# A change to a kernel

A Trainium2 kernel in Tile. Each change is traced through the code before it is run; then its result is given, and at the end why.

## The inputs

From the reference program:

~~~python
D_MODEL = 1024
BATCH = 1
SEQ = 256
DEPTH = 1
HEAD_DIM = 64
N_HEADS_NA = 8
N_HEADS_DIL = 8
D_NA = N_HEADS_NA * HEAD_DIM
D_DIL = N_HEADS_DIL * HEAD_DIM
D_MIX = D_NA + D_DIL
GRID_W = 64
NA_ROWS_MAX = 8
NA_COLS = 16
DIL_CONFIGS = ((128, 1), (512, 4), (2048, 16))
Q_BLOCK = 128
PEER_HEADS = 8
PEER_NKEYS = 128
PEER_N = PEER_NKEYS * PEER_NKEYS
PEER_DKEY = 256
PEER_TOPK = 16
PEER_TOKEN_BLOCK = 128
EPS = 1e-6
kernel_name = "hybrid_na_dilated_peer_block"
_drawn_inputs = setup_inputs
def setup_inputs(seed: int = 0) -> dict:
    key = jax.random.key(seed)
    ks = jax.random.split(key, 16)
    f32 = jnp.float32
    L, D = DEPTH, D_MODEL
    def nrm(k, shape, std):
        return jax.random.normal(k, shape, f32) * std
    return {
        "x": nrm(ks[0], (BATCH, SEQ, D), 1.0),
        "c": nrm(ks[1], (BATCH, D), 1.0),
        "ada_w": nrm(ks[2], (L, D, 6 * D), 0.5 * D ** -0.5),
        "ada_b": nrm(ks[3], (L, 6 * D), 0.01),
        "norm1_g": 1.0 + nrm(ks[4], (L, D), 0.02),
        "w_in": nrm(ks[5], (L, D, 3 * D_MIX), D ** -0.5),
        "na_rpb": nrm(ks[6], (L, N_HEADS_NA, 2 * NA_ROWS_MAX - 1, 2 * NA_COLS - 1), 0.1),
        "out_norm_na_g": 1.0 + nrm(ks[7], (L, D_NA), 0.02),
        "out_norm_dil_g": 1.0 + nrm(ks[8], (L, D_DIL), 0.02),
        "w_out": nrm(ks[9], (L, D_MIX, D), D_MIX ** -0.5),
        "norm2_g": 1.0 + nrm(ks[10], (L, D), 0.02),
        "peer_wq": nrm(ks[11], (L, D, PEER_HEADS * PEER_DKEY), D ** -0.5),
        "peer_subkeys": nrm(ks[12], (L, 2, PEER_NKEYS, PEER_DKEY // 2), (PEER_DKEY // 2) ** -0.5),
        "peer_u": nrm(ks[13], (L, PEER_N, D), D ** -0.5),
        "peer_v": nrm(ks[14], (L, PEER_N, D), 1.0),
        "final_g": 1.0 + nrm(ks[15], (D,), 0.02),
    }
def setup_inputs(seed=0):
    import zlib
    import numpy as np
    out = dict(_drawn_inputs(seed))
    spreads = {}
    factors = {'norm1_g': 4.169,
     'na_rpb': 2.865,
     'out_norm_na_g': 69.623,
     'out_norm_dil_g': 71.765,
     'final_g': 23.04,
     'norm2_g': 17.964}
    for name, (base, spread) in spreads.items():
        noise = np.random.default_rng([zlib.crc32(name.encode()), seed]).standard_normal(out[name].shape)
        drawn = base * np.exp(spread * noise) if base else spread * noise
        out[name] = __import__('jax').numpy.asarray(drawn.astype(out[name].dtype))
    for name, factor in factors.items():
        out[name] = (out[name] * factor).astype(out[name].dtype)
    return out
~~~

## The kernel

This version passes the check below.

~~~python
import numpy as np
from contextlib import ExitStack
import concourse.bass as bass
import concourse.tile as tile
from concourse import mybir
F32 = mybir.dt.float32
F32R = mybir.dt.float32r
I32 = mybir.dt.int32
U32 = mybir.dt.uint32
AF = mybir.ActivationFunctionType
OP = mybir.AluOpType
AX = mybir.AxisListType
D = 1024
S = 256
HD = 64
NH = 8
NKEY = 128
TOPK = 16
NEXP = NKEY * NKEY
EPS = 1e-6
BIG = 1e30
LOW = -3e38
AHEAD = 28
BESIDE = 38
LEAD = 1
LATE = 2
E2AT = 0
GATE2 = 90
ENDLEAD = 2
LAST = 3
GIB = 8
WI = 'bbbbbbbbbbbb'
LEADS = (0, 1, 2, 2, 2, 2, 2, 2)
WARM = (3, 1)
QC = 4
WO = "bbbbbbbb"
KX = 8
CP = (4, 4, 4, 4, 4, 4, 9, 9)
NPAIR = 2
PRE = 2
KW = "cbcbcbcc"
KV = "bccc"
HEADS = ((), (), (0,), (1,), (2,), (3,), (4, 5), (6, 7), (8, 9), (10, 11), (12, 13), (14, 15), (), (), (), ())
ADA = (1, 1, 0, 1, 1, 1, 1, 1, 1, 1, 1, 1, 1, 0, 0, 0)
NP = 4
NB = [TOPK // (a + 1) for a in range(TOPK)]
START = [sum(NB[:a]) for a in range(TOPK)]
NCAND = sum(NB)
C_C, C_ADAB, C_N1, C_N2, C_ON = 0, 8, 56, 64, 72
NCOLS = 80
def body(tc, xT, cols, ada, w_in, e2, w_out, wq, sk, u, v, fg, const, dil, out, dump=None):
    nc = tc.nc
    with ExitStack() as top:
        P0 = top.enter_context(tc.tile_pool(name="p0", bufs=1))
        UN = top.enter_context(tc.tile_pool(name="units", bufs=4))
        DR = top.enter_context(tc.tile_pool(name="dr", bufs=1, space=bass.MemoryType.DRAM))
        PM = top.enter_context(tc.tile_pool(name="pm", bufs=2, space=bass.MemoryType.PSUM))
        def dmp(name, ap):
            if dump is not None and name in dump:
                nc.gpsimd.dma_start(dump[name], ap)
        def load(src):
            t = UN.tile([128, 1024], F32, tag="raw", name="raw")
            nc.sync.dma_start(t, src)
            return t
        def split(raw, eng):
            hi = UN.tile([128, 1024], F32R, tag="hi", name="hi")
            nc.scalar.activation(hi, raw, AF.Copy)
            lo = UN.tile([128, 1024], F32R, tag="lo", name="lo")
            eng.tensor_tensor(lo, raw, hi.bitcast(F32), op=OP.subtract)
            return hi, lo
        order = []
        for i in range(4):
            order += [(w_in[0, 2 * i + j], KW[2 * i + j]) for j in range(2)]
            order.insert(len(order) - (i == 3), (w_in[0, 8 + i], KV[i]))
        rest = [w_in[1, 4 * w + i] for i in range(2) for w in range(2)]
        rest += [w_in[1, 8 + i] for i in range(4)]
        rest += [w_in[1, 4 * w + i] for i in range(2, 4) for w in range(2)]
        order += list(zip(rest, WI))
        order += [(w_out[g, i], WO[4 * g + i]) for g in range(2) for i in range(4)]
        order += [(wq[i], "c" if i < QC else "b") for i in range(16)]
        order += [(u[i], "b") for i in range(AHEAD + BESIDE)]
        order += [(v[i], "c") for i in range(AHEAD + BESIDE - 1)]
        for i in range(AHEAD + BESIDE - 1, NKEY - LAST):
            order += [(u[i + 1], "c"), (v[i], "c")]
        order += [(u[i], "c") for i in range(NKEY - LAST + 1, NKEY)]
        order += [(v[i], "c") for i in range(NKEY - LAST, NKEY)]
        ready = []
        taken = [0, 0]
        lead = [0]
        def unit():
            while len(ready) <= min(taken[0] + lead[0], len(order) - 1):
                src, kind = order[len(ready)]
                taken[1] += kind == "a"
                eng = nc.gpsimd if kind == "b" or kind == "a" and taken[1] % 2 else nc.vector
                ready.append(split(load(src), eng))
            taken[0] += 1
            return ready[taken[0] - 1]
        def mm3(ps, wh, wl, ah, al, first, last):
            nc.tensor.matmul(ps, wh, ah, start=first, stop=False)
            nc.tensor.matmul(ps, wh, al, start=False, stop=False)
            return nc.tensor.matmul(ps, wl, ah, start=False, stop=last)
        def mmT(ps, hl, act):
            h = hl[0].rearrange("p (k c) -> p k c", k=8)
            l = hl[1].rearrange("p (k c) -> p k c", k=8)
            for k in range(8):
                ins = mm3(ps, h[:, k, :], l[:, k, :], act[0][:, k, :], act[1][:, k, :], k == 0, k == 7)
            return ins
        col = P0.tile([128, NCOLS], F32)
        nc.sync.dma_start(col, cols)
        cst = P0.tile([128, 320], F32)
        ident, iota, mask = cst[:, 0:128], cst[:, 128:256], cst[:, 256:320]
        ones = P0.tile([128, 128], F32)
        nc.vector.memset(ones, 1.0)
        eps = P0.tile([128, 1], F32)
        nc.vector.memset(eps, EPS)
        half = P0.tile([128, 2], F32)
        nc.vector.memset(half, -0.5)
        mod = P0.tile([128, 6, 8], F32)
        def act_tiles(name):
            return tuple(P0.tile([128, 8, S], F32R, tag="h" + x, name=name + x) for x in "hl")
        x1d = DR.tile([2, 128, D], F32)
        g2d = DR.tile([8, 128], F32)
        sild = DR.tile([1, D], F32)
        iT = P0.tile([128, S], F32)
        jT = P0.tile([128, S], F32)
        gT = P0.tile([128, S], F32)
        def rstd(m, pool):
            r = pool.tile([128, 2], F32, name="rs", bufs=2)
            rstd.ins = nc.gpsimd.tensor_tensor(r, m, half, op=OP.pow).ins
            return r
        pre2 = top.enter_context(ExitStack())
        with ExitStack() as pre:
            PP = pre.enter_context(tc.tile_pool(name="pp", bufs=2, space=bass.MemoryType.PSUM))
            A = ExitStack()
            PA = A.enter_context(tc.tile_pool(name="pa", bufs=1))
            x_s = PA.tile([128, 8, S], F32)
            sq = PA.tile([128, 8, S], F32, tag="xd", name="sq1")
            zero = PA.tile([128, 512], F32, tag="xt", name="zero", bufs=2)
            nc.gpsimd.memset(zero, 0.0)
            nc.sync.dma_start(cst, const)
            sil = PA.tile([128, 8], F32)
            nc.scalar.activation(sil, col[:, C_C:C_C + 8], AF.Exp, scale=-1.0)
            nc.vector.tensor_scalar(sil, sil, 1.0, None, op0=OP.add)
            nc.vector.reciprocal(sil, sil)
            nc.vector.tensor_mul(sil, sil, col[:, C_C:C_C + 8])
            dg8 = PA.tile([128, 8, 128], F32, tag="e2s", name="dg8")
            nc.vector.tensor_tensor(dg8, ident[:, None, :].to_broadcast([128, 8, 128]), sil[:, :, None].to_broadcast([128, 8, 128]),
                                    op=OP.mult)
            silb = PA.tile([128, D], F32)
            for i in range(2):
                ps = PP.tile([128, 512], F32, tag="acc", name="silp")
                nc.tensor.matmul(ps, ones, dg8[:, 4 * i:4 * i + 4, :].rearrange("p k c -> p (k c)"), start=True, stop=True)
                nc.scalar.activation(silb[:, i * 512:(i + 1) * 512], ps, AF.Copy)
            nc.gpsimd.dma_start(sild, silb[0:1, :])
            gain0 = {s: PA.tile([128, 8], F32, name=f"gain0{s}") for s in (1, 4)}
            gain = {s: PA.tile([128, 8], F32, name=f"gain{s}") for s in (1, 4)}
            for s in gain0:
                nc.vector.tensor_scalar(gain0[s], col[:, C_ADAB + 8 * s:C_ADAB + 8 * s + 8], 1.0, None, op0=OP.add)
            def block_sum(s, k, raw):
                m = mod[:, s, k:k + 1]
                init = 0.0 if s in gain else col[:, C_ADAB + 8 * s + k:C_ADAB + 8 * s + k + 1]
                nc.vector.tensor_tensor_reduce(raw, raw, silb, 1.0, init, OP.mult, OP.add, m)
                if s in gain:
                    c = (C_N1 if s == 1 else C_N2) + k
                    nc.vector.tensor_scalar(gain[s][:, k:k + 1], m, gain0[s][:, k:k + 1], col[:, c:c + 1], op0=OP.add, op1=OP.mult)
            def load_pair(b, step, tag, n):
                raw = PA.tile([128, 2, D], F32, tag=tag, name="araw", bufs=n)
                nc.sync.dma_start(raw, bass.AP(tensor=ada.tensor, offset=ada.offset + b * 128 * D,
                                               ap=[[D, 128], [step * 128 * D, 2], [1, D]]))
                return raw
            raws = {}
            def load_first(k):
                raws[k] = load_pair(k, 8, *(("pair", NPAIR), ("pair", NPAIR), ("oTh", 1), ("oTl", 1), ("e2s", 1))[k % 5])
            def ada_unit(s, k):
                raw = load_pair(8 * s + 2 * k, 1, "pair", NPAIR)
                for i in range(2):
                    block_sum(s, 2 * k + i, raw[:, i, :])
            def warm(n):
                for i in range(n):
                    ps = PP.tile([128, 512], F32, tag="PT", name="warm")
                    nc.tensor.matmul(ps, ones, silb[:, 0:512], start=True, stop=True)
            def x1_square(b):
                t = PA.tile([128, S], F32, tag="p", name="xsq", bufs=NP)
                nc.scalar.activation(t, x_s[:, b, :], AF.Square)
                if b == 0:
                    x1_square.sum = t
                elif b < 7:
                    nc.vector.tensor_add(x1_square.sum, x1_square.sum, t)
                return t
            def x1_copy(b0):
                for T in range(2):
                    tp = PP.tile([128, 512], F32, tag="PT", name="xp")
                    for b in range(4):
                        nc.tensor.transpose(tp[:, b * 128:(b + 1) * 128], x_s[:, b0 + b, T * 128:(T + 1) * 128], ident)
                    xt = PA.tile([128, 512], F32, tag="xt", name="xt", bufs=2)
                    nc.scalar.activation(xt, tp, AF.Copy)
                    nc.scalar.dma_start(x1d[T, :, b0 * 128:(b0 + 4) * 128], xt)
            def spread(r, pool, tag):
                dg = PA.tile([128, 2, 128], F32, tag="dg", name="dg")
                ps = pool.tile([128, 512], F32, tag=tag, name="rps")
                nc.vector.tensor_tensor(dg, ident[:, None, :].to_broadcast([128, 2, 128]), r[:, :, None].to_broadcast([128, 2, 128]),
                                        op=OP.mult)
                nc.tensor.matmul(ps[:, :S], ones, dg.rearrange("p t c -> p (t c)"), start=True, stop=True)
                return ps[:, :S]
            def mean_sq(ssq, n):
                m = PA.tile([128, 2], F32, name="ms", bufs=2)
                for T in range(2):
                    nc.scalar.activation(m[:, T:T + 1], ssq[T], AF.Identity, scale=1.0 / n, bias=eps)
                return m
            def normed(rb, k, eng):
                eng.tensor_mul(xr[:, k, :], x_s[:, k, :], rb)
            def modulate(g, sh, dst, k, dve, eng):
                gk, b = g[:, k:k + 1], mod[:, sh, k:k + 1]
                t = PA.tile([128, S], F32, tag="t8", name="t8", bufs=4)
                hi = dst[0][:, k, :]
                nc.scalar.activation(hi, xr[:, k, :], AF.Identity, scale=gk, bias=b)
                if dve:
                    nc.vector.tensor_scalar(t, xr[:, k, :], gk, b, op0=OP.mult, op1=OP.add)
                else:
                    nc.scalar.activation(t, xr[:, k, :], AF.Identity, scale=gk, bias=b)
                eng.tensor_tensor(dst[1][:, k, :], t, hi.bitcast(F32), op=OP.subtract)
            xv = xT.rearrange("p (k t) -> p k t", k=8)
            for i in range(2):
                nc.sync.dma_start(x_s[:, 4 * i:4 * i + 4, :], xv[:, 4 * i:4 * i + 4, :])
            for k in range(PRE):
                load_first(k)
            qkp = [(PM if i < 2 else PP).tile([128, 512], F32, tag="mm" if i < 2 else "PT", name="qkp") for i in range(4)]
            for t in qkp:
                nc.tensor.matmul(t, ones, zero, start=True, stop=False)
            for i in range(2):
                nc.scalar.activation(sq[:, 4 * i:4 * i + 4, :], x_s[:, 4 * i:4 * i + 4, :], AF.Square)
                nc.vector.tensor_add(sq[:, 4 * i:4 * i + 2, :], sq[:, 4 * i:4 * i + 2, :], sq[:, 4 * i + 2:4 * i + 4, :])
            nc.vector.tensor_add(sq[:, 0:2, :], sq[:, 0:2, :], sq[:, 4:6, :])
            ssq = PP.tile([128, 256], F32, tag="S", name="ssq")
            for T in range(2):
                for i in range(2):
                    nc.tensor.matmul(ssq[:, T:T + 1], sq[:, i, T * 128:(T + 1) * 128], ones[:, 0:1], start=i == 0, stop=i == 1)
            rb = PA.tile([128, S], F32)
            nc.scalar.activation(rb, spread(rstd(mean_sq([ssq[:, T:T + 1] for T in range(2)], D), PA), PP, "acc"), AF.Copy)
            xr = PA.tile([128, 8, S], F32, tag="xd", name="xr1")
            h1 = act_tiles("h1")
            q_s = [PA.tile([128, 4, S], F32, name=f"q{g}") for g in range(2)]
            k_s = [PA.tile([128, 4, S], F32, name=f"k{g}") for g in range(2)]
            v_s = [PA.tile([128, 2, 512], F32, name=f"v{g}") for g in range(2)]
            ada_left = [(s, k) for s in (2, 3, 4) for k in range(4)]
            def more_ada():
                if ada_left:
                    ada_unit(*ada_left.pop(0))
            def qk_out(g, which, b, ps):
                if which == 0:
                    nc.scalar.activation(q_s[g][:, b, :], ps, AF.Copy, scale=-HD ** -0.5)
                elif g == 0:
                    nc.vector.tensor_copy(k_s[g][:, b, :], ps)
                else:
                    nc.scalar.activation(k_s[g][:, b, :], ps, AF.Copy)
            def qk_unit(g, which, b):
                hl = unit()
                ps = PM.tile([128, 512], F32, tag="mm", name="ps")
                mmT(ps[:, :S], hl, h1)
                qk_out(g, which, b, ps[:, :S])
            def qk_slice(k, hl):
                for c in range(8):
                    if c == CP[k]:
                        next_block(k + 2)
                    cs = slice(c * 128, (c + 1) * 128)
                    ps = qkp[c // 2][:, c % 2 * S:(c % 2 + 1) * S]
                    for w, a in ((0, 0), (0, 1), (1, 0)):
                        nc.tensor.matmul(ps, hl[w][:, cs], h1[a][:, k, :], start=False, stop=k == 7 and c % 2 == 1 and w == 1)
            vps = {}
            def v_unit(g, b):
                hl = unit()
                if b == 0:
                    vps[g] = [(PM if g else PP).tile([128, 512], F32, tag="mm" if g else "acc", name="vps") for _ in range(2)]
                for kk in range(2):
                    for T in range(2):
                        a = [h1[x][:, 2 * b + kk, T * 128:(T + 1) * 128] for x in range(2)]
                        w = [hl[x][:, kk * 512:(kk + 1) * 512] for x in range(2)]
                        mm3(vps[g][T], a[0], a[1], w[0], w[1], b == 0 and kk == 0, b == 3 and kk == 1)
                if b == 3:
                    nc.scalar.activation(v_s[g][:, 0, :], vps[g][0], AF.Copy)
                    nc.vector.tensor_copy(v_s[g][:, 1, :], vps[g][1])
            osb = {}
            probs = {}
            def att_scores(g, h):
                o = (h % 2) * 64
                ri = PA.tile([128, 2], F32, tag="ri", name="ri", bufs=4)
                ps = []
                for T in range(2):
                    sp = PP.tile([128, 256], F32, tag="S", name="sp")
                    nc.tensor.matmul(sp, q_s[g][o:o + 64, h // 2, T * 128:(T + 1) * 128], k_s[g][o:o + 64, h // 2, :],
                                     start=True, stop=True)
                    if g == 0:
                        bias = e2s[:, h, 2 - 2 * T:6 - 2 * T, :].rearrange("p s k -> p (s k)")
                    else:
                        bias = dls[:, h, 128 - 128 * T:384 - 128 * T]
                    st = PA.tile([128, 256], F32, tag="st", name="st", bufs=3)
                    mn = PA.tile([128, 1], F32, tag="mn", name="mn", bufs=4)
                    nc.vector.tensor_tensor_reduce(st, sp, bias, 1.0, 3e38, OP.add, OP.min, mn)
                    p = PA.tile([128, 256], F32, tag="p", name="p", bufs=NP)
                    nc.scalar.activation(p, st, AF.Exp, scale=-1.0, bias=mn, accum_out=ri[:, T:T + 1])
                    ps.append(p)
                probs[g, h] = ps, ri
            def att_turn(g, h):
                ps, ri = probs[g, h]
                pT = PP.tile([128, 2, 2, 128], F32, tag="PT", name="pTp")
                for T in range(2):
                    for b in range(2):
                        nc.tensor.transpose(pT[:, b, T, :], ps[T][:, b * 128:(b + 1) * 128], ident)
                pts = PA.tile([128, 2, 2, 128], F32, tag="pts", name="pts", bufs=2)
                nc.scalar.activation(pts, pT, AF.Copy)
                nc.vector.reciprocal(ri, ri)
                probs[g, h] = pts, ri
            def att_values(g, h):
                pts, ri = probs.pop((g, h))
                if h == 0:
                    osb[g] = PA.tile([128, 2, 512], F32, name=f"os{g}")
                op = PP.tile([128, 2, HD], F32, tag="acc", name="op")
                for T in range(2):
                    for b in range(2):
                        nc.tensor.matmul(op[:, T, :], pts[:, b, T, :], v_s[g][:, b, h * HD:(h + 1) * HD],
                                         start=b == 0, stop=b == 1)
                nc.vector.tensor_tensor(osb[g][:, :, h * HD:(h + 1) * HD], op, ri[:, :, None].to_broadcast([128, 2, HD]),
                                        op=OP.mult)
            oT = (PA.tile([128, 8, S], F32R, tag="oTh", name="oTh"), PA.tile([128, 8, S], F32R, tag="oTl", name="oTl"))
            def att_block(g, b):
                tp = PP.tile([128, 512], F32, tag="PT", name="tp")
                for T in range(2):
                    nc.tensor.transpose(tp[:, T * 128:(T + 1) * 128], osb[g][:, T, b * 128:(b + 1) * 128], ident)
                gn = col[:, C_ON + 4 * g + b:C_ON + 4 * g + b + 1]
                hi = oT[0][:, 4 * g + b, :]
                nc.scalar.activation(hi, tp[:, :S], AF.Copy, scale=gn)
                nc.vector.scalar_tensor_tensor(oT[1][:, 4 * g + b, :], tp[:, :S], gn, hi.bitcast(F32),
                                               op0=OP.mult, op1=OP.subtract)
            rbs = {}
            def att_norm(g):
                sq = PA.tile([128, 2], F32, tag="osq", name="osq")
                scr = PA.tile([128, 512], F32, tag="scr", name="scr")
                for T in range(2):
                    nc.scalar.activation(scr, osb[g][:, T, :], AF.Square, accum_out=sq[:, T:T + 1])
                rbs[g] = PA.tile([128, S], F32, name=f"rb{g}")
                ps = spread(rstd(mean_sq([sq[:, T:T + 1] for T in range(2)], 512), PA), PP, "acc")
                nc.scalar.activation(rbs[g], ps, AF.Copy)
            def wo_unit(g, c2):
                hl = unit()
                hv = [t.rearrange("p (k c) -> p k c", k=4) for t in hl]
                for cc in range(2):
                    ps = PM.tile([128, 512], F32, tag="mm", name="ps")
                    for k in range(4):
                        mm3(ps[:, :S], hv[0][:, k, cc * 128:(cc + 1) * 128], hv[1][:, k, cc * 128:(cc + 1) * 128],
                            oT[0][:, 4 * g + k, :], oT[1][:, 4 * g + k, :], k == 0, k == 3)
                    b = 2 * c2 + cc
                    t = PA.tile([128, S], F32, tag="t8", name="yt", bufs=4)
                    nc.vector.tensor_mul(t, ps[:, :S], rbs[g])
                    nc.vector.scalar_tensor_tensor(x_s[:, b, :], t, mod[:, 2, b:b + 1], x_s[:, b, :],
                                                   op0=OP.mult, op1=OP.add)
            def next_block(k):
                for s in range(2):
                    block_sum(s, k, raws[k][:, s, :])
                normed(rb, k, nc.gpsimd if k < KX else nc.vector)
                modulate(gain[1], 0, h1, k, False, nc.gpsimd)
            next_block(0)
            next_block(1)
            for k in range(8):
                lead[0] = LEADS[k]
                hl = unit() if k < 7 else None
                if k + PRE < 8:
                    load_first(k + PRE)
                if k == 7:
                    v_unit(0, 3)
                    hl = unit()
                qk_slice(k, hl)
                if k % 2 and k < 7:
                    v_unit(0, k // 2)
            e2s = PA.tile([128, NH, 6, 64], F32, tag="e2s", name="e2s")
            e3 = e2s.rearrange("p h s k -> p (h s) k")
            lead[0] = LEAD
            for c in range(8):
                qk_out(0, c // 4, c % 4, qkp[c // 2][:, c % 2 * S:(c % 2 + 1) * S])
            dmp("h1", h1[0].bitcast(F32))
            steps = [lambda i=i, w=w: qk_unit(1, w, i) for i in range(2) for w in range(2)]
            steps += [lambda i=i: v_unit(1, i) for i in range(4)]
            steps += [lambda i=i, w=w: qk_unit(1, w, i) for i in range(2, 4) for w in range(2)]
            steps += [lambda i=i: wo_unit(0, i) for i in range(4)]
            queue = [h for hs in HEADS for h in hs]
            at = {h: i for i, hs in enumerate(HEADS) for h in hs}
            for i in range(len(steps)):
                if i == E2AT:
                    nc.sync.dma_start(e2s, e2.rearrange("p (h s k) -> p h s k", h=NH, s=6))
                steps[i]()
                for n in range(ADA[i]):
                    more_ada()
                if i == 1:
                    nc.vector.tensor_tensor(e3, mask[:, None, :].to_broadcast([128, NH * 6, 64]), e3, op=OP.subtract)
                for d, stage in ((0, att_scores), (1, att_turn), (2, att_values), (3, att_block)):
                    for h in queue:
                        if at[h] + d == i and (d < 3 or h % 2):
                            stage(h // 8, h % 8 if d < 3 else h % 8 // 2)
                            if d == 2 and h % 8 == 7:
                                att_norm(h // 8)
                            if d == 0 and h == 7:
                                dls = PA.tile([128, NH, 384], F32, tag="xd", name="dls")
                                nc.sync.dma_start(dls, dil.rearrange("p (h s) -> p h s", h=NH))
            att_block(1, 3)
            while ada_left:
                more_ada()
            dmp("oT", oT[0].bitcast(F32))
            for i in range(4):
                wo_unit(1, i)
                for b in (2 * i, 2 * i + 1):
                    last = x1_square(b)
                if i == 1:
                    x1_copy(0)
            ssq = [PP.tile([128, 512], F32, tag="acc", name="ssq2") for _ in range(2)]
            for n, t in enumerate((x1_square.sum, last)):
                for T in range(2):
                    nc.tensor.matmul(ssq[T][:, 0:1], t[:, T * 128:(T + 1) * 128], ones[:, 0:1], start=n == 0, stop=n == 1)
            m = mean_sq([ssq[T][:, 0:1] for T in range(2)], D)
            x1_copy(4)
            warm(WARM[0])
            dmp("x1T", x_s)
            rb = spread(rstd(m, PA), PP, "S")
            warm(WARM[1])
            h2 = act_tiles("h2")
            xr = PA.tile([128, 8, S], F32, tag="xd", name="xr2")
            for k in range(8):
                normed(rb, k, nc.vector)
                modulate(gain[4], 3, h2, k, True, nc.gpsimd if k % 2 else nc.vector)
            dmp("h2", h2[0].bitcast(F32))
            A.close()
            GAP = top.enter_context(tc.tile_pool(name="gap", bufs=1))
            GA = GAP.tile([128, AHEAD, S], F32)
            WK = top.enter_context(tc.tile_pool(name="wk", bufs=2))
            mm_ins = {}
            def u_chunk(i):
                hl = unit()
                ps = PM.tile([128, 512], F32, tag="mm", name="ps")
                mm_ins[i] = mmT(ps[:, :S], hl, h2).ins
                return ps
            B = ExitStack()
            PB = B.enter_context(tc.tile_pool(name="pb", bufs=1))
            sks = PB.tile([128, 2, NKEY], F32)
            nc.sync.dma_start(sks, sk.rearrange("p (a n) -> p a n", a=2))
            tv = PB.tile([128, 2, 2, NH, TOPK], F32)
            ti = PB.tile([128, 2, 2, NH, TOPK], U32)
            tf = PB.tile([128, 2, 2, NH, TOPK], F32)
            def top16(vals, idx, src, scr):
                nc.vector.max(vals[:, 0:8], src)
                nc.vector.max_index(idx[:, 0:8], vals[:, 0:8], src)
                nc.vector.match_replace(scr, vals[:, 0:8], src, LOW)
                nc.vector.max(vals[:, 8:16], scr)
                nc.vector.max_index(idx[:, 8:16], vals[:, 8:16], scr)
            scores = {}
            qts = {}
            def q_unit(h, p):
                hl = unit()
                ps = PM.tile([128, 512], F32, tag="mm", name="ps")
                mmT(ps[:, :S], hl, h2)
                qts[h, p] = PB.tile([128, S], F32, tag="qt", name="qt", bufs=3)
                nc.scalar.activation(qts[h, p], ps[:, :S], AF.Copy)
            def score(h, p):
                qt = qts.pop((h, p))
                sp = PP.tile([128, 2, NKEY], F32, tag="S", name="scp")
                for T in range(2):
                    nc.tensor.matmul(sp[:, T, :], qt[:, T * 128:(T + 1) * 128], sks[:, p, :], start=True, stop=True)
                ss = PB.tile([128, 2, NKEY], F32, tag="ss", name="ss", bufs=16)
                nc.scalar.activation(ss, sp, AF.Copy)
                scores[h, p] = ss
            def best_keys(h):
                for p in range(2):
                    for T in range(2):
                        s2 = PB.tile([128, NKEY], F32, tag="s2", name="s2", bufs=2)
                        top16(tv[:, T, p, h, :], ti[:, T, p, h, :], scores[h, p][:, T, :], s2)
            cv = PB.tile([128, 2, NH, NCAND], F32)
            ci = PB.tile([128, 2, NH, NCAND], F32)
            bv = PB.tile([128, 2, NH, TOPK], F32)
            bi = PB.tile([128, 2, NH, TOPK], U32)
            bf = PB.tile([128, 2, NH, TOPK], F32)
            idf = PB.tile([128, 2, NH, TOPK], F32)
            def pairs(dst, t, T, hs, n):
                for a0, a1 in ((0, 1), (1, 2), (2, 3), (3, 4), (4, 5), (5, 8), (8, 16)):
                    nb = NB[a0]
                    w = a1 - a0
                    s0 = START[a0]
                    o = dst[:, T, hs, s0:s0 + w * nb].rearrange("p h (a b) -> p h a b", a=w)
                    nc.vector.tensor_tensor(o, t[:, T, 0, hs, a0:a1, None].to_broadcast([128, n, w, nb]),
                                            t[:, T, 1, hs, None, 0:nb].to_broadcast([128, n, w, nb]), op=OP.add)
            def candidates(h0, n):
                hs = slice(h0, h0 + n)
                for T in range(2):
                    nc.vector.tensor_scalar(tf[:, T, 0, hs, :], ti[:, T, 0, hs, :], float(NKEY), None, op0=OP.mult)
                    nc.vector.tensor_copy(tf[:, T, 1, hs, :], ti[:, T, 1, hs, :])
                    pairs(cv, tv, T, hs, n)
                    pairs(ci, tf, T, hs, n)
                    for h in range(h0, h0 + n):
                        s2 = PB.tile([128, NCAND], F32, tag="c2", name="c2", bufs=2)
                        top16(bv[:, T, h, :], bi[:, T, h, :], cv[:, T, h, :], s2)
                    nc.vector.tensor_copy(bf[:, T, hs, :], bi[:, T, hs, :])
                    for h in range(h0, h0 + n):
                        eq = PB.tile([128, TOPK, NCAND], F32, tag="eq", name="eq", bufs=2)
                        nc.vector.tensor_tensor(eq, bf[:, T, h, :, None].to_broadcast([128, TOPK, NCAND]),
                                                iota[:, None, 0:NCAND].to_broadcast([128, TOPK, NCAND]), op=OP.is_equal)
                        nc.vector.tensor_tensor(eq, eq, ci[:, T, h, None, :].to_broadcast([128, TOPK, NCAND]), op=OP.mult)
                        nc.vector.tensor_reduce(idf[:, T, h, :], eq, axis=AX.X, op=OP.add)
            def finish_routing(after):
                gt = PB.tile([128, 2, NH, TOPK], F32)
                gs = PB.tile([128, 2, NH], F32)
                nc.vector.tensor_tensor(gt, bv, bv[:, :, :, 0:1].to_broadcast([128, 2, NH, TOPK]), op=OP.subtract)
                with tc.issue_after(after):
                    nc.scalar.activation(gt, gt, AF.Exp)
                nc.vector.tensor_reduce(gs, gt, axis=AX.X, op=OP.add)
                nc.vector.reciprocal(gs, gs)
                nc.vector.tensor_tensor(gt, gt, gs[:, :, :, None].to_broadcast([128, 2, NH, TOPK]), op=OP.mult)
                idi = PB.tile([128, 2, 128], I32)
                nc.vector.tensor_copy(idi, idf.rearrange("p t h k -> p t (h k)"))
                ii = PB.tile([128, 2, 2, 128], I32)
                nc.vector.tensor_scalar(ii[:, 0], idi, 7, None, op0=OP.logical_shift_right)
                nc.vector.tensor_scalar(ii[:, 1], idi, 127, None, op0=OP.bitwise_and)
                fi = PB.tile([128, 2, 2, 128], F32)
                nc.vector.tensor_copy(fi, ii)
                for src, dst in ((fi[:, 0], iT), (fi[:, 1], jT), (gt.rearrange("p t h k -> p t (h k)"), gT)):
                    tp = PP.tile([128, 2, 128], F32, tag="PT", name="rtp")
                    for T in range(2):
                        with tc.issue_after(mm_ins[AHEAD - LATE - 1]):
                            nc.tensor.transpose(tp[:, T, :], src[:, T, :], ident)
                    nc.vector.tensor_copy(dst, tp.rearrange("p a b -> p (a b)"))
            def look_ahead(i):
                ps = u_chunk(i)
                return nc.scalar.activation(GA[:, i, :], ps[:, :S], AF.Gelu)
            for h in range(NH):
                for p in range(2):
                    with tc.issue_after(rstd.ins):
                        q_unit(h, p)
                    if h or p:
                        score(*divmod(2 * h + p - 1, 2))
            score(NH - 1, 1)
            for h in range(NH):
                best_keys(h)
                if h % 2:
                    candidates(h - 1, 2)
            for i in range(AHEAD - LATE):
                ins = look_ahead(i)
            finish_routing(ins.ins)
            for i in range(AHEAD - LATE, AHEAD):
                look_ahead(i)
            dmp("iT", iT)
            dmp("jT", jT)
            dmp("gT", gT)
            B.close()
        GBP = top.enter_context(tc.tile_pool(name="gbp", bufs=1))
        GB = GBP.tile([128, NKEY - AHEAD, S], F32)
        def cell(i, t0, t1):
            return GA[:, i, t0:t1] if i < AHEAD else GB[:, i - AHEAD, t0:t1]
        done = AHEAD
        PG = pre2.enter_context(tc.tile_pool(name="pg", bufs=2, space=bass.MemoryType.PSUM))
        for n in range(S // 4):
            t0 = 4 * n
            gp = PG.tile([128, 4, NKEY], F32, tag="g", name="gp")
            jm = WK.tile([128, 4, 128], F32, tag="wx", name="jm", bufs=4)
            nc.vector.tensor_tensor(jm, iota[:, None, :].to_broadcast([128, 4, 128]),
                                    jT[:, t0:t0 + 4, None].to_broadcast([128, 4, 128]), op=OP.is_equal)
            gi = WK.tile([128, 4, 128], F32, tag="wx", name="gi", bufs=4)
            for t in range(t0, t0 + 4):
                nc.vector.tensor_scalar(gi[:, t - t0, :], iota, iT[:, t:t + 1], gT[:, t:t + 1], op0=OP.is_equal, op1=OP.mult)
                nc.tensor.matmul(gp[:, t - t0, :], jm[:, t - t0, :], gi[:, t - t0, :], start=True, stop=True)
            gv = gp.rearrange("p t i -> p i t")
            ga = GA[:, :, t0:t0 + 4]
            nc.vector.tensor_tensor(ga, gv[:, 0:AHEAD, :], ga, op=OP.mult)
            m = done - AHEAD
            if m:
                gb = GB[:, 0:m, t0:t0 + 4]
                nc.vector.tensor_tensor(gb, gv[:, AHEAD:done, :], gb, op=OP.mult)
            nc.scalar.activation(GB[:, m:, t0:t0 + 4], gv[:, done:, :], AF.Copy)
            while (done - AHEAD) * (S // 4) < (n + 1) * BESIDE:
                te = t0 + 4
                ps = u_chunk(done)
                w = WK.tile([128, S], F32, tag="w", name="w")
                nc.scalar.activation(w[:, :te], ps[:, :te], AF.Gelu)
                nc.vector.tensor_mul(cell(done, 0, te), w[:, :te], cell(done, 0, te))
                if te < S:
                    nc.scalar.activation(cell(done, te, S), ps[:, te:S], AF.Gelu)
                done += 1
        with tc.tile_pool(name="py", bufs=1, space=bass.MemoryType.PSUM) as PY:
            yp = [[PY.tile([128, 512], F32, name=f"y{T}{f}") for f in range(2)] for T in range(2)]
            W = {}
            def gated(i):
                if i < done:
                    w = cell(i, 0, S)
                else:
                    ps = u_chunk(i)
                    w = WK.tile([128, S], F32, tag="w", name="w")
                    nc.scalar.activation(w, ps[:, :S], AF.Gelu)
                    nc.vector.tensor_mul(w, w, cell(i, 0, S))
                wx = WK.tile([128, 2, S], F32R, tag="wx", name="wx", bufs=4)
                wh, wl = wx[:, 0, :], wx[:, 1, :]
                nc.scalar.activation(wh, w, AF.Copy)
                nc.vector.tensor_sub(wl, w, wh.bitcast(F32))
                W[i] = (wh, wl)
            def give(i, hl, T, f):
                ts, fs = slice(T * 128, (T + 1) * 128), slice(f * 512, (f + 1) * 512)
                wh, wl = W[i]
                mm3(yp[T][f], wh[:, ts], wl[:, ts], hl[0][:, fs], hl[1][:, fs], i == 0, i == NKEY - 1)
            def row(t):
                return load(bass.AP(tensor=t.tensor, offset=t.offset, ap=[[0, 128], [1, D]]))
            def gate2(k):
                if k == 0:
                    gate2.sil = row(sild)
                if k:
                    c = C_ADAB + 40 + k - 1
                    nc.vector.tensor_tensor_reduce(gate2.raw, gate2.raw, gate2.sil, 1.0, col[:, c:c + 1], OP.mult, OP.add,
                                                   mod[:, 5, k - 1:k])
                if k < 8:
                    gate2.raw = load(ada[(40 + k) * 128:(41 + k) * 128, :])
                else:
                    gp = PG.tile([128, 512], F32, tag="g", name="gp2")
                    nc.tensor.transpose(gp[0:8, 0:128], mod[:, 5, :], ident)
                    g2r = WK.tile([8, 128], F32, tag="w", name="g2r")
                    nc.scalar.activation(g2r, gp[0:8, 0:128], AF.Copy)
                    nc.gpsimd.dma_start(g2d, g2r)
            gated(0)
            for i in range(NKEY - LAST):
                gated(i + 1)
                if GATE2 <= i <= GATE2 + 8:
                    gate2(i - GATE2)
                hl = unit()
                for T in range(2):
                    for f in range(2):
                        give(i, hl, T, f)
            lead[0] = ENDLEAD
            for i in range(NKEY - LAST + 1, NKEY):
                gated(i)
            hls = [unit() for i in range(LAST)]
            for T in range(2):
                for f in range(2):
                    for i in range(LAST):
                        give(NKEY - LAST + i, hls[i], T, f)
            g2b, fgb = row(g2d), row(fg)
            ssq = WK.tile([128, 2, 2], F32, name="fssq")
            m = WK.tile([128, 2], F32, name="fms")
            r = WK.tile([128, 2], F32, name="frs")
            x1 = [load(x1d[T]) for T in range(2)]
            ys = [UN.tile([128, D], F32, tag="hi", name="yo") for T in range(2)]
            def scale_out(T, f):
                fs = slice(f * 512, (f + 1) * 512)
                if f == 0:
                    nc.scalar.activation(ys[T][:, fs], ys[T][:, fs], AF.Copy, scale=r[:, T:T + 1])
                else:
                    (nc.vector if T else nc.gpsimd).tensor_scalar(ys[T][:, fs], ys[T][:, fs], r[:, T:T + 1], None, op0=OP.mult)
                nc.sync.dma_start(out[T * 128:(T + 1) * 128, fs], ys[T][:, fs])
            for T in range(2):
                y = ys[T]
                scr = UN.tile([128, D], F32, tag="lo", name="scr")
                for f in range(2):
                    fs = slice(f * 512, (f + 1) * 512)
                    nc.vector.tensor_tensor(y[:, fs], yp[T][f], g2b[:, fs], op=OP.mult)
                    nc.vector.tensor_add(y[:, fs], y[:, fs], x1[T][:, fs])
                    nc.scalar.activation(scr[:, fs], y[:, fs], AF.Square, scale=D ** -0.5, accum_out=ssq[:, T, f:f + 1])
                nc.vector.tensor_scalar(m[:, T:T + 1], ssq[:, T, 0:1], ssq[:, T, 1:2], EPS, op0=OP.add, op1=OP.add)
                nc.gpsimd.tensor_tensor(r[:, T:T + 1], m[:, T:T + 1], half[:, 0:1], op=OP.pow)
                for f in range(2):
                    fs = slice(f * 512, (f + 1) * 512)
                    (nc.vector if T else nc.gpsimd).tensor_mul(y[:, fs], y[:, fs], fgb[:, fs])
                if T == 0:
                    scale_out(0, 1)
            scale_out(0, 0)
            for f in (1, 0):
                scale_out(1, f)
def constants():
    c = np.arange(128)
    const = np.zeros((128, 320), np.float32)
    const[:, 0:128] = np.eye(128)
    const[:, 128:256] = np.arange(128)
    c0 = np.clip(c % 64 - 8, 0, 64 - 16)[:, None]
    kc = np.arange(64)[None, :]
    const[:, 256:320] = np.where((kc >= c0) & (kc < c0 + 16), 0.0, BIG)
    d = np.abs(np.arange(384)[None, :] - 128 - c[:, None])
    m = (d <= 64).astype(np.float64) + (d % 4 == 0) + (d % 16 == 0)
    lm = np.log(np.maximum(m, 1.0))
    dil = np.empty((128, NH, 384), np.float32)
    for h in range(NH):
        dil[:, h, :] = np.where(m > 0, 2.0 ** -(h + 1) * d - lm, BIG)
    return const, dil.reshape(128, NH * 384)
def _t_units(w, n):
    return np.ascontiguousarray(w.reshape(8, 128, n, 128).transpose(2, 1, 0, 3)).reshape(n, 128, 1024)
def layout(x, c, ada_w, ada_b, norm1_g, w_in, na_rpb, out_norm_na_g, out_norm_dil_g,
           w_out, norm2_g, peer_wq, peer_subkeys, peer_u, peer_v, final_g):
    A = np.ascontiguousarray
    x, c, ada_w, ada_b, norm1_g, w_in, na_rpb, out_norm_na_g, out_norm_dil_g, w_out, norm2_g, peer_wq, peer_subkeys, \
        peer_u, peer_v, final_g = (np.asarray(a) for a in (
            x, c, ada_w, ada_b, norm1_g, w_in, na_rpb, out_norm_na_g, out_norm_dil_g, w_out, norm2_g, peer_wq,
            peer_subkeys, peer_u, peer_v, final_g))
    a = {}
    a["xT"] = A(x[0].T.reshape(8, 128, S).transpose(1, 0, 2)).reshape(128, 8 * S)
    cl = [c[0], ada_b[0], norm1_g[0], norm2_g[0], out_norm_na_g[0], out_norm_dil_g[0]]
    a["cols"] = A(np.concatenate([z.reshape(-1, 128).T for z in cl], axis=1))
    a["ada"] = A(ada_w[0].T)
    wi = []
    for g in range(2):
        b = g * 1536
        vw = w_in[0][:, b + 1024:b + 1536].reshape(4, 2, 128, 512).transpose(0, 2, 1, 3).reshape(4, 128, 1024)
        qk = w_in[0][:, b:b + 1024]
        wi.append(np.concatenate([_t_units(qk, 8) if g else qk.reshape(8, 128, 1024), vw], axis=0))
    a["w_in"] = A(np.stack(wi))
    rp = np.zeros((NH, 7, 127), np.float32)
    rp[:, :, 48:79] = na_rpb[0][:, 4:11, :]
    e2 = np.empty((2, 64, NH, 6, 64), np.float32)
    for r2 in range(2):
        for cc in range(64):
            e2[r2, cc] = rp[:, 1 - r2:7 - r2, 63 - cc:127 - cc]
    a["e2"] = e2.reshape(128, NH * 6 * 64)
    a["w_out"] = A(w_out[0].reshape(2, 4, 128, 4, 256).transpose(0, 3, 2, 1, 4)).reshape(2, 4, 128, 1024)
    a["wq"] = _t_units(peer_wq[0], 16)
    a["sk"] = A(peer_subkeys[0].transpose(2, 0, 1)).reshape(128, 2 * NKEY)
    a["u"] = A(peer_u[0].reshape(NKEY, 128, 8, 128).transpose(0, 3, 2, 1)).reshape(NKEY, 128, 1024)
    a["v"] = A(peer_v[0].reshape(NKEY, 128, 1024))
    a["fg"] = A(final_g[None, :])
    a["const"], a["dil"] = constants()
    return a
def kernel(**inputs):
    import concourse.bacc as bacc
    from concourse.bass_utils import run_bass_kernel_spmd
    nc = bacc.Bacc("TRN2", target_bir_lowering=False, num_devices=1)
    arrays, args = {}, {}
    for name, a in layout(**inputs).items():
        arrays["in_" + name] = a
        args[name] = nc.dram_tensor("in_" + name, a.shape, mybir.dt.from_np(a.dtype), kind="ExternalInput").ap()
    args["out"] = nc.dram_tensor("out_0", (S, D), F32, kind="ExternalOutput").ap()
    with tile.TileContext(nc) as tc:
        body(tc, **args)
    r = run_bass_kernel_spmd(nc, [arrays], core_ids=[0])
    return np.asarray(r.results[0]["out_0"]).reshape(1, S, D)
~~~

## The check

Each version is built for the chip and then run in the instruction-level simulator with its race detector on. The run must end, and the outputs must be finite and agree with the reference within bounds. A version can fail by a data race, a semaphore race, a deadlock, NaN or inf, wrong values, a read of memory that it has not written, or a refusal by the build. The simulator fills memory that was never written with NaN and refuses most reads of bytes that still belong to an earlier tile. Tile gives a tile its slot at its first write; tiles of one tag take their slots in the order in which the code first writes them, while other ready work may be reordered; a deadlock over slots is found when the kernel is built.

## Change 1, to the kernel above

~~~diff
--- before.py
+++ after.py
@@ -29,19 +29,20 @@
 ENDLEAD = 2
 LAST = 3
 GIB = 8
-WI = 'bbbbbbbbbbbb'
+WI = 'bbbbbbbb'
 LEADS = (0, 1, 2, 2, 2, 2, 2, 2)
 WARM = (3, 1)
 QC = 4
 WO = "bbbbbbbb"
-KX = 8
+KX = 'bbcc'
+MASK = 0
 CP = (4, 4, 4, 4, 4, 4, 9, 9)
 NPAIR = 2
 PRE = 2
 KW = "cbcbcbcc"
 KV = "bccc"
-HEADS = ((), (), (0,), (1,), (2,), (3,), (4, 5), (6, 7), (8, 9), (10, 11), (12, 13), (14, 15), (), (), (), ())
-ADA = (1, 1, 0, 1, 1, 1, 1, 1, 1, 1, 1, 1, 1, 0, 0, 0)
+HEADS = ((), (0,), (1, 2), (3, 4), (5, 6), (7, 8), (9, 10), (11, 12), (13, 14), (15,), (), ())
+ADA = (1, 1, 1, 1, 1, 1, 1, 1, 1, 1, 1, 1)
 NP = 4
 NB = [TOPK // (a + 1) for a in range(TOPK)]
 START = [sum(NB[:a]) for a in range(TOPK)]
@@ -71,10 +72,10 @@
         order = []
         for i in range(4):
             order += [(w_in[0, 2 * i + j], KW[2 * i + j]) for j in range(2)]
-            order.insert(len(order) - (i == 3), (w_in[0, 8 + i], KV[i]))
-        rest = [w_in[1, 4 * w + i] for i in range(2) for w in range(2)]
-        rest += [w_in[1, 8 + i] for i in range(4)]
-        rest += [w_in[1, 4 * w + i] for i in range(2, 4) for w in range(2)]
+            extra = [(w_in[0, 8 + i], KV[i]), (w_in[1, i], KX[i])]
+            at = len(order) - (i == 3)
+            order[at:at] = extra
+        rest = [w_in[1, 8 + i] for i in range(4)] + [w_in[1, 4 + 2 * i + w] for i in range(2) for w in range(2)]
         order += list(zip(rest, WI))
         order += [(w_out[g, i], WO[4 * g + i]) for g in range(2) for i in range(4)]
         order += [(wq[i], "c" if i < QC else "b") for i in range(16)]
@@ -224,9 +225,11 @@
                 nc.sync.dma_start(x_s[:, 4 * i:4 * i + 4, :], xv[:, 4 * i:4 * i + 4, :])
             for k in range(PRE):
                 load_first(k)
-            qkp = [(PM if i < 2 else PP).tile([128, 512], F32, tag="mm" if i < 2 else "PT", name="qkp") for i in range(4)]
-            for t in qkp:
+            def bank(pool, tag):
+                t = pool.tile([128, 512], F32, tag=tag, name="qkp")
                 nc.tensor.matmul(t, ones, zero, start=True, stop=False)
+                return t
+            qkp = [bank(PM, "mm"), bank(PM, "mm"), bank(PP, "PT"), bank(PP, "PT")]
             for i in range(2):
                 nc.scalar.activation(sq[:, 4 * i:4 * i + 4, :], x_s[:, 4 * i:4 * i + 4, :], AF.Square)
                 nc.vector.tensor_add(sq[:, 4 * i:4 * i + 2, :], sq[:, 4 * i:4 * i + 2, :], sq[:, 4 * i + 2:4 * i + 4, :])
@@ -258,14 +261,25 @@
                 ps = PM.tile([128, 512], F32, tag="mm", name="ps")
                 mmT(ps[:, :S], hl, h1)
                 qk_out(g, which, b, ps[:, :S])
+            def slices(k, ps, w):
+                for c in range(w[0].shape[1] // 128):
+                    o = ps[c // 2][:, c % 2 * S:(c % 2 + 1) * S]
+                    for x, a in ((0, 0), (0, 1), (1, 0)):
+                        nc.tensor.matmul(o, w[x][:, c * 128:(c + 1) * 128], h1[a][:, k, :], start=False,
+                                         stop=k == 7 and c % 2 == 1 and x == 1)
+                    yield
+            def x_unit(i):
+                hl = unit()
+                if i == 0:
+                    xp.extend([bank(PP, "S"), bank(PP, "S")])
+                for kk in range(2):
+                    for _ in slices(2 * i + kk, xp, [t[:, kk * 512:(kk + 1) * 512] for t in hl]):
+                        pass
+            xp = []
             def qk_slice(k, hl):
-                for c in range(8):
+                for c, _ in enumerate(slices(k, qkp, hl)):
                     if c == CP[k]:
                         next_block(k + 2)
-                    cs = slice(c * 128, (c + 1) * 128)
-                    ps = qkp[c // 2][:, c % 2 * S:(c % 2 + 1) * S]
-                    for w, a in ((0, 0), (0, 1), (1, 0)):
-                        nc.tensor.matmul(ps, hl[w][:, cs], h1[a][:, k, :], start=False, stop=k == 7 and c % 2 == 1 and w == 1)
             vps = {}
             def v_unit(g, b):
                 hl = unit()
@@ -356,7 +370,7 @@
             def next_block(k):
                 for s in range(2):
                     block_sum(s, k, raws[k][:, s, :])
-                normed(rb, k, nc.gpsimd if k < KX else nc.vector)
+                normed(rb, k, nc.gpsimd)
                 modulate(gain[1], 0, h1, k, False, nc.gpsimd)
             next_block(0)
             next_block(1)
@@ -367,18 +381,21 @@
                     load_first(k + PRE)
                 if k == 7:
                     v_unit(0, 3)
+                    x_unit(3)
                     hl = unit()
                 qk_slice(k, hl)
                 if k % 2 and k < 7:
                     v_unit(0, k // 2)
+                    x_unit(k // 2)
             e2s = PA.tile([128, NH, 6, 64], F32, tag="e2s", name="e2s")
             e3 = e2s.rearrange("p h s k -> p (h s) k")
             lead[0] = LEAD
             for c in range(8):
                 qk_out(0, c // 4, c % 4, qkp[c // 2][:, c % 2 * S:(c % 2 + 1) * S])
+            for c in range(4):
+                qk_out(1, c // 2, c % 2, xp[c // 2][:, c % 2 * S:(c % 2 + 1) * S])
             dmp("h1", h1[0].bitcast(F32))
-            steps = [lambda i=i, w=w: qk_unit(1, w, i) for i in range(2) for w in range(2)]
-            steps += [lambda i=i: v_unit(1, i) for i in range(4)]
+            steps = [lambda i=i: v_unit(1, i) for i in range(4)]
             steps += [lambda i=i, w=w: qk_unit(1, w, i) for i in range(2, 4) for w in range(2)]
             steps += [lambda i=i: wo_unit(0, i) for i in range(4)]
             queue = [h for hs in HEADS for h in hs]
@@ -389,7 +406,7 @@
                 steps[i]()
                 for n in range(ADA[i]):
                     more_ada()
-                if i == 1:
+                if i == MASK:
                     nc.vector.tensor_tensor(e3, mask[:, None, :].to_broadcast([128, NH * 6, 64]), e3, op=OP.subtract)
                 for d, stage in ((0, att_scores), (1, att_turn), (2, att_values), (3, att_block)):
                     for h in queue:
@@ -698,7 +715,10 @@
         b = g * 1536
         vw = w_in[0][:, b + 1024:b + 1536].reshape(4, 2, 128, 512).transpose(0, 2, 1, 3).reshape(4, 128, 1024)
         qk = w_in[0][:, b:b + 1024]
-        wi.append(np.concatenate([_t_units(qk, 8) if g else qk.reshape(8, 128, 1024), vw], axis=0))
+        if g:
+            xw = np.concatenate([qk[:, 0:256], qk[:, 512:768]], axis=1).reshape(4, 2, 128, 512).transpose(0, 2, 1, 3).reshape(4, 128, 1024)
+            qk = np.concatenate([xw, _t_units(qk, 8)[[2, 6, 3, 7]]], axis=0)
+        wi.append(np.concatenate([qk.reshape(8, 128, 1024), vw], axis=0))
     a["w_in"] = A(np.stack(wi))
     rp = np.zeros((NH, 7, 127), np.float32)
     rp[:, :, 48:79] = na_rpb[0][:, 4:11, :]
~~~

### Trace

1. The diff, hunk by hunk.
 - Constants: `WI` goes from 12 letters to 8, `KX` becomes a string, `MASK = 0` is new, and `HEADS` and `ADA` shrink from 16 entries to 12.
 - `order`: a group-1 unit `w_in[1, i]` follows each group-0 value unit, and `rest` becomes 8 units.
 - `bank`: wraps the zeroing matmul, and allocates in tags `mm`, `PT` and later `S`.
 - `slices`, `x_unit`, `xp`: a generator over column blocks, with two banks of tag `S` accumulating group-1 q and k blocks 0 and 1.
 - `next_block`: `normed` always on gpsimd.
 - k loop: an `x_unit` call after each `v_unit(0, ...)`.
 - After the loop: four `qk_out(1, ...)`. `steps` loses its first four units and has 12 entries.
 - The mask subtraction moves to step 0.
 - `layout`: group 1 is repacked.

2. Does the unit stream still match its consumers? `order` gives w0 w1 V0 X0, w2 w3 V1 X1, w4 w5 V2 X2. For i = 3, `at = len(order) - (i == 3)` gives w6 V3 X3 w7. The loop takes w0 at k=0, then w1, V0, X0 at k=1. At k=6 it takes w6, and at k=7 V3, X3, then w7 through `hl = unit()`. These agree. `rest` is V(1) 0..3, then `w_in[1, 4..7]`, eight items against eight letters in `WI`. `steps` consumes four values, then (i=2,w=0), (2,1), (3,0), (3,1). The layout index `[2, 6, 3, 7]` is q2, k2, q3, k3. Closed.

3. Is the X data right? `reshape(4, 2, 128, 512).transpose(0, 2, 1, 3)` puts row (2i+kk)*128+p at unit i, partition p, half kk. `x_unit` pairs half kk with `h1[a][:, 2*i+kk, :]`. Columns 0:256 are q0, q1 and 256:512 are k0, k1. `qk_out(1, c // 2, c % 2, xp[c // 2]...)` sends c=0 to q0 and c=3 to k1. On the right side, `_t_units(qk, 8)` still uses the old `qk`. Closed.

4. Are the new banks legal and zeroed in time? PSUM holds PM `mm` 2, `acc` 2, `PT` 2 and `S` 2, making 8 banks. A [128,512] fp32 tile is exactly 2 KiB, the bank size the Trainium skill's PSUM page states. Tag `S` carries `ssq`, then both `xp`, then `sp`. `ssq` ends with `mean_sq`, and no `sp` comes before step 1, by which time the four `qk_out(1, ...)` release `xp`. The opening matmul with `start=True` covers all 512 columns, and later ones use `start=False`, so both halves add onto zero. `zero` is in tag `xt`, whose next tiles come in `x1_copy`. Closed.

5. Does `x_unit` read `h1` blocks that exist? `next_block(k + 2)` runs within `qk_slice(k)` at c=4, now after that c's matmuls rather than before them. Blocks 2 and 3 come at k=0 and 1, and block 7 at k=5. `x_unit(0)` after k=1 needs blocks 0 and 1, and `x_unit(3)` at k=7 needs 6 and 7. Closed.

6. Mask and bias: step 0 issues the `e2s` load, then `v_unit(1, 0)`, then the subtraction under `i == MASK`. Head 0 is scored at i=1. The slot of tag `e2s` last held `raws[4]`, read by `next_block(4)`. `dls` is made after head 7 at i=5, and head 8 follows in the same `for h in queue` pass, so the name is bound. Closed.

7. Are group-1 projections ready for their heads? Heads 8 to 11 use blocks 0 and 1, from `xp`. Head 12 (block 2) is scored at i=7, after q2 at i=4 and k2 at i=5. Head 14 (block 3) is scored at i=8, after k3 at i=7. Group-1 values end at i=3. Closed.

8. Are group-0 outputs ready for `wo_unit(0, ...)`? `steps` indices: 0-3 values, 4-7 q/k, 8-11 `wo_unit(0, 0..3)`. From the new `HEADS`, at[1]=2, at[3]=3, at[5]=4 and at[7]=5. The line `if at[h] + d == i and (d < 3 or h % 2)` calls `att_block(0, 0)` at i=5, `(0, 1)` at 6, `(0, 2)` at 7 and `(0, 3)` at 8. `att_norm(0)` falls at i=7, so `rbs[0]` exists.

9. At i=8, which comes first? The body reads `steps[i]()` and only afterwards the `for d, stage in ...` loop. So `wo_unit(0, 0)` is emitted before `att_block(0, 3)`. Its loop `for k in range(4)` passes `oT[0][:, 4 * g + k, :]` and `oT[1][:, 4 * g + k, :]`. With k=3 that is block 3, whose only writer is `att_block(0, 3)`. Before the change head 7 stood at 7, its block was written at 10, and `wo_unit(0, 0)` ran at 12.

10. Can scheduling put the write first? Dependencies are recorded in program order, so the later write of block 3 is a write after this read and must follow it. No other line writes `oT` block 3.

11. What is in those bytes? `oT` took its slots at its first write, `att_block(0, 0)` at i=5. Tags `oTh` and `oTl` earlier held ada pairs: `load_first` puts k=2 and k=7 in `oTh` and k=3 in `oTl`. Each pair is 2*1024*4 = 8192 bytes per partition, the same as 8*256*4 for `oT`. Block 3 lies at bytes 3072 to 4096 of each, so it still holds ada weights of an earlier tile. That read is refused. If the bytes were let through, `wo_unit(0, 0)` would compute finite but wrong x1 columns.

12. Remaining places. `ADA` has twelve ones for twelve entries of `ada_left`, and `mod[:, 2]` is complete by i=3, ahead of i=8. Two heads per step use `p` with 4 slots, `ri` 4 and `pts` 2. New writes wait for transposes and value matmuls whose inputs are ready, which the scheduler can move forward, so no cycle shows. `wo_unit(0, 1)` at i=9 comes after block 3 is written.

13. Weighing: order, layout, banks and the mask close. One fault remains, and it occurs on every schedule: the k=3 matmuls of `wo_unit(0, 0)` read `oT` block 3 one stage before it is written, over bytes left by an ada tile. The forecast is a refused read of another tile's data, ahead of any comparison of values.

Verdict before the run: it reads memory that it has not written, or goes out of bounds (chance of passing: 3 in 100).

### Result

The version read memory that it had not written, or went out of bounds.

~~~text
RuntimeError: Attempt to read data for sbuf tensor oTh_158 (id: 40) accessed memory that's potentially conflicting with
  - araw_496 (line 168, 
~~~

## Trying a fix

Step 9 found this fault. The message's oTh_158 is `oT[0]`, whose block 3 `wo_unit(0, 0)` reads too early at i=8. The message's araw_496 is an ada pair that used tag `oTh` earlier. The message is cut after "line 168".

~~~diff
--- before.py
+++ after.py
@@ -42,5 +42,5 @@
 KW = "cbcbcbcc"
 KV = "bccc"
-HEADS = ((), (0,), (1, 2), (3, 4), (5, 6), (7, 8), (9, 10), (11, 12), (13, 14), (15,), (), ())
+HEADS = ((), (0, 1), (2, 3), (4, 5), (6, 7), (8,), (9, 10), (11, 12), (13, 14), (15,), (), ())
 ADA = (1, 1, 1, 1, 1, 1, 1, 1, 1, 1, 1, 1)
 NP = 4
~~~

Head 7 now stands at 4, so `att_block(0, 3)` is emitted at i=7 and `att_norm(0)` at i=6, before `wo_unit(0, 0)` at i=8. Group-1 heads keep their steps, and `HEADS` keeps 12 entries. Heads 0 and 1 follow the mask of step 0. Pairs of heads press on `p`, `ri` and `pts` as the pairs already there did. The remaining risk is a value or slot fault that the refused read hid. Chance of passing: 88 in 100.

The patched version passed the check.

The run confirms that block 3 of `oT` is now written in time and that no second fault was hidden; the patched version was not run on a chip. The patch cures the fault. It gives up no part of the change: heads 1, 3, 5 and 7 move one step earlier, and head 8 stands alone at 5. Running the stage loop ahead of `steps[i]()` is another place to mend, untested.

## Why change 1 failed

The rule is that an emitted read takes only what earlier calls wrote: program order sets the dependence, and a later write cannot feed it. Before the change a step lay between block 3's write and its reader. On a chip the k=3 matmuls would use the products that `block_sum` left there and give wrong x1 in blocks 0 and 1. This follows from the code; not run.

The trace in hindsight. Step 9 decided it, by the order within i=8; steps 8 and 10 hold as well. One detail of step 11 is false: `block_sum` passes `raw` as the output of its `tensor_tensor_reduce`, so the pair's bytes hold ada weights times `silb`, not the ada weights themselves; the refused read is the same. Step 12's closing on cycles leaned partly on the scheduler moving ready work; the failing version reached the simulator, so no slot cycle stopped it. The patched version ended within the check, which settles the doubt over the unit stream, the `xp` banks and the packing for the simulator.

To carry over. When a change shortens or regroups a staged schedule, compute for each consumer step the step at which its last producer is emitted, and within an equal step check which the loop body emits first.
